# A change to a kernel

A Trainium2 kernel in Tile. Each change is traced through the code before it is run; then its result is given, and at the end why.

## The inputs

From the reference program:

~~~python
D_MODEL = 2048
BATCH = 1
SEQ = 256
DEPTH = 1
HEAD_DIM = 64
N_FOX_HEADS = 16
N_DIL_HEADS = 16
FOX_WIDTH = N_FOX_HEADS * HEAD_DIM
DIL_WIDTH = N_DIL_HEADS * HEAD_DIM
MIX_WIDTH = FOX_WIDTH + DIL_WIDTH
ROPE_THETA = 500000.0
ROPE_DIM = HEAD_DIM // 4
DILATED_PAIRS = ((128, 1), (512, 4), (2048, 16))
Q_BLOCK = 128
PEER_HEADS = 8
PEER_N_KEYS = 128
PEER_N_EXPERTS = PEER_N_KEYS * PEER_N_KEYS
PEER_KEY_DIM = 256
PEER_HALF = PEER_KEY_DIM // 2
PEER_TOPK = 16
PEER_TOKEN_BLOCK = 128
RMS_EPS = 1e-6
IN_COLS = 3 * FOX_WIDTH + N_FOX_HEADS + 3 * DIL_WIDTH
PLE_DIM = 256
D_CONV = D_MODEL // 2
CONV_K = 3
D_REC = D_MODEL // 2
HG_HEAD_DIM = 128
HG_HEADS = D_REC // HG_HEAD_DIM
HG_VDIM = D_REC // HG_HEADS
CHUNK = 64
EPS = 1e-6
LB_FLOOR = 1e-30
IN_SPLITS = [D_CONV, D_CONV, D_CONV, D_CONV,
             D_REC, D_REC, D_REC, D_REC,
             D_MODEL, D_MODEL]
IN_COLS_2 = sum(IN_SPLITS)
_drawn_inputs = setup_inputs
def setup_inputs(seed=0):
    out = dict(first_inputs(seed))
    for name, value in second_inputs(seed + 1).items():
        if name != "x":
            out[name + "_2"] = value
    return out
def setup_inputs(seed=0):
    import zlib
    import numpy as np
    out = dict(_drawn_inputs(seed))
    spreads = {}
    factors = {'fox_out_gain': 4.857,
     'dil_out_gain': 4.738,
     'ffn_norm_gain': 8.0,
     'final_norm_gain': 2.694,
     'norm_mix_g_2': 4.107,
     'hg_norm_g_2': 64.0,
     'ple_norm_g_2': 64.0,
     'final_norm_g_2': 7.724,
     'p_2': 8.0,
     'w_ple_gate_2': 8.0,
     'w_ple_proj_2': 8.0}
    for name, (base, spread) in spreads.items():
        noise = np.random.default_rng([zlib.crc32(name.encode()), seed]).standard_normal(out[name].shape)
        drawn = base * np.exp(spread * noise) if base else spread * noise
        out[name] = __import__('jax').numpy.asarray(drawn.astype(out[name].dtype))
    for name, factor in factors.items():
        out[name] = (out[name] * factor).astype(out[name].dtype)
    return out
~~~

## The kernel

This version passes the check below. Parts that the changes do not touch are left out, as marked.

~~~python
from collections import deque
from contextlib import ExitStack
import concourse.act_sets as act_sets
import concourse.bass as bass
import concourse.tile as tile
from concourse import mybir
from concourse._compat import with_exitstack
F32 = mybir.dt.float32
F32R = mybir.dt.float32r
BF16 = mybir.dt.bfloat16
I32 = mybir.dt.int32
U8 = mybir.dt.uint8
U32 = mybir.dt.uint32
AF = mybir.ActivationFunctionType
OP = mybir.AluOpType
AX = mybir.AxisListType
PSUM = bass.MemoryType.PSUM
DRAM = bass.MemoryType.DRAM
D = 2048
T = 256
EPS = 1e-6
HL = 5
# ... lines 23 to 29 stand in the diff
class Ctx:
    pass
class Stream:
    def __init__(self, k, units):
        self.k, self.units = k, units
        self.raw, self.w, self.done, self.i = {}, {}, 0, 0
    def _half(self, parts=1):
        nc, k = self.k.nc, self.k
        u, i = divmod(self.done, 2)
        if u >= len(self.units):
            return
        self.done += 1
        ap, n = self.units[u]
        if i == 0:
            self.raw = k.p_raw.tile([128, 2080], F32, name="raw", tag="raw")
            for j in range(parts):
                s = slice(j * n // parts, (j + 1) * n // parts)
                nc.sync.dma_start(self.raw[:, s], ap[:, s])
        m = n // 2
        hl = k.p_hl.tile([128, 2, 1040], F32R, name="whl", tag="whl")
        hi, lo, r = hl[:, 0, :m], hl[:, 1, :m], self.raw[:, i * m:(i + 1) * m]
        for s in (slice(0, m // 2), slice(m // 2, m)) if parts > 1 else (slice(0, m),):
            nc.scalar.copy(hi[:, s], r[:, s])
            nc.vector.tensor_sub(lo[:, s], r[:, s], hi[:, s].bitcast(F32))
        self.w.setdefault(u, []).append((hi, lo))
    def next(self):
# ... lines 56 to 58 left out
        return self.w.pop(self.i - 1)
# ... lines 60 to 62 left out
def fm(k, acc, w, act, k0=0, nk=16, part=None):
    ah, al = act
    part = part or (0, nk)
    for j in range(*part):
        hi, lo = w[(j + k0) // 8]
        f = slice((j + k0) % 8 * 128, ((j + k0) % 8 + 1) * 128)
# ... lines 69 to 74 left out
def tm(k, accs, halves, act, kb, first, last, nk=2, n=512, off=0, pitch=None, final=True, toks=(0, 1)):
    ah, al = act
    pitch = pitch or n
    for i, (hi, lo) in enumerate(halves):
        for j in range(nk):
            m = slice(off + j * pitch, off + j * pitch + n)
            kk = kb + i * nk + j
            st, sp = first and i + j == 0, last and i == len(halves) - 1 and j == nk - 1
            for t in toks:
                ts = slice(t * 128, (t + 1) * 128)
# ... lines 85 to 89 left out
def rsqrt(k, out, x, eng=None):
# ... lines 91 to 93 left out
    i = k.p_sm.tile([128, 8], I32, name="rs_i", tag="rs_i")[:, :n]
    a = k.p_sm.tile([128, 8], F32, name="rs_a", tag="rs_a")[:, :n]
    nc.vector.tensor_scalar(i, x.bitcast(I32), 1, None, op0=OP.logical_shift_right)
    nc.vector.tensor_scalar(out.bitcast(I32), i, -1.0, float(0x5F3759DF), op0=OP.mult, op1=OP.add)
    for _ in range(3):
        eng.tensor_mul(a, out, out)
        if eng is nc.vector:
            eng.scalar_tensor_tensor(a, a, -0.5, x, op0=OP.mult, op1=OP.mult)
            eng.scalar_tensor_tensor(out, a, 1.5, out, op0=OP.add, op1=OP.mult)
        else:
            eng.tensor_mul(a, a, x)
            eng.tensor_scalar(a, a, -0.5, 1.5, op0=OP.mult, op1=OP.add)
            eng.tensor_mul(out, out, a)
def bank(k, tag):
    return k.p_ps.tile([128, 512], F32, name=tag, tag=tag)
def exp_ln(k):
    i = [t.name for t in act_sets.SETS].index("natural_log_exp_and_others")
    k.nc.scalar.add_instruction(mybir.InstLoadActFuncSet(
        name=k.nc.get_next_instruction_name(), engine=mybir.EngineType.Activation, ins=[], outs=[],
        act_func_set_id=i))
def after(k, n, f):
    k.due.setdefault(k.tick + n, []).append(f)
def pump(k, n=1):
    for _ in range(n):
        k.tick += 1
        for f in k.due.pop(k.tick, ()):
# ... lines 120 to 125 stand in the diff
def diags(k, r):
    dgs = [k.p_sm.tile([128, 128], F32, name="diag", tag="diag") for t in range(2)]
    for t in range(2):
        k.nc.vector.tensor_scalar_mul(dgs[t], k.ident, r[:, t:t + 1])
    return dgs
def row_bc(k, out, r):
    nc = k.nc
    ps = bank(k, "bg")
    for t, dg in enumerate(r if isinstance(r, list) else diags(k, r)):
        nc.tensor.matmul(ps[:, t * 128:(t + 1) * 128], k.ones, dg, start=True, stop=True)
    nc.vector.tensor_copy(out, ps[:, :256])
def split(k, hi, lo, src, gain=None):
    nc = k.nc
    if gain is None:
        nc.scalar.copy(hi, src)
        nc.vector.tensor_sub(lo, src, hi.bitcast(F32))
    else:
        nc.scalar.mul(hi, src, gain)
        nc.vector.scalar_tensor_tensor(lo, src, gain, hi.bitcast(F32), op0=OP.mult, op1=OP.subtract)
def chunk_T(k, c, gains):
    nc = k.nc
    ah, al = k.act
    for q in range(2):
        ps = bank(k, "bg")
        for e in range(2):
            f = c * 512 + (q * 2 + e) * 128
            for t in range(2):
                nc.tensor.transpose(ps[:, e * 256 + t * 128:e * 256 + (t + 1) * 128],
                                    k.h[:, t, f:f + 128], k.ident)
        for e in range(2):
            kk = c * 4 + q * 2 + e
            split(k, ah[:, kk, :], al[:, kk, :], ps[:, e * 256:(e + 1) * 256], gains[:, kk:kk + 1])
def sumsq_chunk(k, ss, c, toks=(0, 1)):
    nc = k.nc
    for t in toks:
        j = k.p_sm.tile([128, 512], BF16, name="junk", tag="junk", bufs=1)
        s = k.h[:, t, c * 512:(c + 1) * 512]
        nc.scalar.activation(j, s, AF.Square, accum_out=ss[:, t, c:c + 1])
def mean_eps(k, out, ss, n):
    nc = k.nc
    nc.vector.tensor_reduce(out, ss, axis=AX.X, op=OP.add)
    nc.vector.tensor_scalar(out, out, 1.0 / n, EPS, op0=OP.mult, op1=OP.add)
# ... lines 168 to 175 left out
def attention(k, bias, qT, kT, v, mask, on_pair):
    nc = k.nc
    E, ET, OTp = {}, {}, {}
    def s1(h):
        g, e = h // 2, (h % 2) * 64
        ps = bank(k, "bg")
        if bias:
            for i in range(2):
                nc.tensor.matmul(ps[:, :384], bias[1][:, h:h + 1].to_broadcast([16, 128]), bias[0][:, i, :],
                                 start=i == 0, stop=False)
        for t in range(2):
            o = ps[:, :128] if t == 0 else ps[:, 128:384]
            n = 128 * (t + 1)
            nc.tensor.matmul(o, qT[e:e + 64, g, t * 128:(t + 1) * 128], kT[e:e + 64, g, :n],
# ... lines 190 to 192 left out
        for t in range(2):
            s = slice(0, 128) if t == 0 else slice(128, 384)
            nc.vector.tensor_tensor_reduce(lg[:, s], ps[:, s], mask[:, s], 1.0, BIG, op0=OP.add,
                                           op1=OP.min, accum_out=st[:, t:t + 1])
        for t in range(2):
            s = slice(0, 128) if t == 0 else slice(128, 384)
            nc.scalar.activation(lg[:, s], lg[:, s], AF.Exp, bias=st[:, t:t + 1], scale=-1.0,
                                 accum_out=st[:, 2 + t:3 + t])
        nc.vector.reciprocal(st[:, 4:6], st[:, 2:4])
        for t in range(2):
            s = slice(0, 128) if t == 0 else slice(128, 384)
            nc.vector.tensor_scalar_mul(lg[:, s], lg[:, s], st[:, 4 + t:5 + t])
        E[h] = lg
    def s3(h):
        ps = bank(k, "bg")
        e = E.pop(h)
        for b in range(3):
            nc.tensor.transpose(ps[:, b * 128:(b + 1) * 128], e[:, b * 128:(b + 1) * 128], k.ident)
        et = k.p_at.tile([128, 384], F32, name="et", tag="et")
        nc.scalar.copy(et, ps[:, :384])
        ET[h] = et
    def s4(h):
        g, e = h // 2, (h % 2) * 64
        et = ET.pop(h)
        if h % 2 == 0:
            OTp[g] = bank(k, "bg")
# ... lines 219 to 222 left out
        if h % 2:
            on_pair(g, OTp.pop(g))
# ... lines 225 to 232 left out
def phase_attn(k, A):
    nc, st = k.nc, k.stream
    with ExitStack() as ctx:
        p1 = ctx.enter_context(k.tc.tile_pool(name="p1", bufs=1))
        k.p_at = ctx.enter_context(k.tc.tile_pool(name="p_at", bufs=2))
# ... lines 238 to 244 left out
        def x_split(j0, j1):
            for j in range(j0, j1):
                split(k, ah[:, j, :], al[:, j, :], xg[j // 8][:, j % 8, :], k.gn[:, G_ATT + j:G_ATT + j + 1])
# ... lines 248 to 270 left out
        for c in range(2):
            accs = [[bank(k, ("acc", "bg")[c]) for t in range(2)] for s in range(2)]
            for q in range(4):
# ... lines 274 to 280 left out
                if c == 1 and q == 0:
                    nc.scalar.dma_start(fb, A["fb"].to_broadcast([128, 16]))
                    nc.scalar.dma_start(k.cst, A["cst"])
# ... lines 284 to 295 left out
            fv_acc.append(accs)
            if c == 0:
                continue
            for c in range(2):
                for s in range(2):
                    o = c * 520 + s * 260
                    n = min(260, 1024 - o)
                    for t in range(2):
                        acc = fv_acc[c][s][t]
                        nc.scalar.mul(fv[:, t, o:o + n], acc[:, :n], r[:, t:t + 1])
                        if n < 260:
                            nc.vector.scalar_tensor_tensor(zf[:, t, :], acc[:, n:260], r[:, t:t + 1],
                                                           fb, op0=OP.mult, op1=OP.add)
        fz_b = p1.tile([128, 32], F32, name="fz_b")
        def forget():
# ... lines 311 to 313 left out
            nc.vector.scalar_tensor_tensor(a, z, -1.0, z, op0=OP.mult, op1=OP.min)
            nc.scalar.activation(a, a, AF.Exp)
# ... lines 316 to 318 left out
        def forget_sum():
            b = fz_b
            ps = bank(k, "bg")
# ... lines 322 to 324 left out
            nc.scalar.copy(id16, k.ident[:16, :16])
            for o, n in ((0, 128), (128, 256)):
                split(k, cT[:, 0, o:o + n], cT[:, 1, o:o + n], ps[:16, :n])
        k.bg.extend((forget, forget_sum))
# ... lines 329 to 331 left out
        def on_pair(o, sq, goff):
            def f(g, ps):
                split(k, o[0][:, g, :], o[1][:, g, :], ps[:, :256], k.gn[:, goff + g:goff + g + 1])
# ... lines 335 to 341 left out
        for dst, sc in ((fkT, 1.0), (fqT, -0.125)):
            if dst is fqT:
                drain(k)
                k.bg.extend(attention(k, (cT, id16), fqT, fkT, fv, msk[:, M_F:M_F + 384], on_pair(oF, sqF, G_FOX)))
            for g in range(8):
                w = st.next()
                acc = bank(k, "acc")[:, :256]
                fm(k, acc, w, k.act)
                if dst is fkT and g == 0:
                    row_bc(k, Rb, dgs)
                nc.vector.scalar_tensor_tensor(dst[:, g, :], acc, sc, Rb, op0=OP.mult, op1=OP.mult)
                if dst is fkT or g:
                    pump(k)
        cosv = msk[:, M_COS:M_COS + 16].rearrange("p (t f) -> p t f", t=2)
        sinv = msk[:, M_SIN:M_SIN + 16].rearrange("p (t f) -> p t f", t=2)
        for s in range(3):
            for c in range(2):
# ... lines 359 to 364 stand in the diff
                        k.bg.extend(attention(k, None, dqT, dkT, dv, msk[:, M_D:M_D + 384],
                                              on_pair(oD, sqD, G_DIL)))
                    if q < 3:
                        pump(k)
                if s == 2:
                    for t in range(2):
                        nc.scalar.mul(dv[:, t, c * 512:(c + 1) * 512], accs[t], r[:, t:t + 1])
                    pump(k)
                    continue
                rp = k.p_at.tile([128, 2, 512], F32, name="rp", tag="rp", bufs=1)
                for t in range(2):
                    nc.scalar.mul(rp[:, t, :], accs[t], r[:, t:t + 1])
                for t in range(2):
                    hv = rp[:, t, :].rearrange("p (h e) -> p h e", e=64)
                    x1, x2 = hv[:, :, 0:8], hv[:, :, 8:16]
                    cb = cosv[:, t, None, :].to_broadcast([128, 8, 8])
                    sb = sinv[:, t, None, :].to_broadcast([128, 8, 8])
# ... lines 382 to 388 left out
                pump(k)
                def rope_T(rp=rp, c=c, dst=dkT if s == 1 else dqT, sc=1.0 if s == 1 else -0.125):
                    for q in range(2):
                        ps = bank(k, "bg")
                        for e in range(2):
                            for t in range(2):
                                nc.tensor.transpose(ps[:, e * 256 + t * 128:e * 256 + (t + 1) * 128],
                                                    rp[:, t, (q * 2 + e) * 128:(q * 2 + e + 1) * 128], k.ident)
                        nc.scalar.mul(dst[:, c * 4 + q * 2:c * 4 + q * 2 + 2, :].rearrange("p g t -> p (g t)"), ps, sc)
                k.bg.appendleft(rope_T)
        def rms_feat(sq, nm):
            ps = bank(k, "bg")
# ... lines 401 to 404 left out
            nc.vector.tensor_scalar(m, ps[:, :2], 1.0 / 1024, EPS, op0=OP.mult, op1=OP.add)
            o = p1.tile([128, 2], F32, name=nm)
# ... lines 407 to 409 left out
        for half in range(2):
            if half:
                drain(k)
# ... lines 413 to 416 left out
            for c in range(4):
                accs = [bank(k, "acc") for t in range(2)]
                for q in range(2):
                    tm(k, accs, st.next(), o, q * 4, q == 0, q == 1)
                    pump(k, 2)
                for t in range(2):
                    hv = k.h[:, t, c * 512:(c + 1) * 512]
                    nc.vector.scalar_tensor_tensor(hv, accs[t], rr[:, t:t + 1], hv, op0=OP.mult, op1=OP.add)
                if half:
                    sumsq_chunk(k, k.ss, c)
                    k.bg.append(lambda c=c: chunk_T(k, c, k.gn[:, G_FFN:G_FFN + 16]))
def units_peer(A):
    u = [(A["w_pq"][g], 2048) for g in range(16)]
    u += [(A["down"][i], 2048) for i in range(NE)]
    u += [(A["up"][i], 2048) for i in range(NE)]
    return u
# ... lines 433 to 439 stand in the diff
        keys = [pp.tile([128, 8, 128], F32, name="keys", tag="ght%d" % i) for i in range(2)]
        for i in range(2):
# ... lines 442 to 452 stand in the diff
            for t in range(2):
                nc.tensor.matmul(ps[:, t * 128:(t + 1) * 128], qT[:, t * 128:(t + 1) * 128],
                                 keys[g // 8][:, g % 8, :], start=True, stop=True)
            for t in range(2):
                nc.scalar.mul(sct[t][:, g, :], ps[:, t * 128:(t + 1) * 128], r[:, t:t + 1])
        def top16(vals, idx, s, n, between=()):
            between = list(between) + [None] * 5
            w = pw.tile([128, 256], F32, name="tk", tag="tk")[:, :n]
            for f, g in zip((lambda: nc.vector.max(vals[:, 0:8], s),
                             lambda: nc.vector.match_replace(w, vals[:, 0:8], s, -3.0e38),
                             lambda: nc.vector.max_index(idx[:, 0:8], vals[:, 0:8], s),
                             lambda: nc.vector.max(vals[:, 8:16], w),
# ... lines 465 to 468 left out
        def topk(t, h):
            m = {}
            def a(p, between=()):
                if p == 0:
                    m["v"] = pw.tile([128, 2, 16], F32, name="vals", tag="vals")
                    m["i"] = pw.tile([128, 2, 16], U32, name="idx", tag="idx")
                    m["xf"] = pw.tile([128, 2, 16], F32, name="xf", tag="xf")
                top16(m["v"][:, p, :], m["i"][:, p, :], sct[t][:, 2 * h + p, :], 128, between)
                if p == 1:
                    m["cand"] = pw.tile([128, 16, 16], F32, name="cand", tag="cand")
                    nc.gpsimd.tensor_add(m["cand"], m["v"][:, 0, :, None].to_broadcast([128, 16, 16]),
                                         m["v"][:, 1, None, :].to_broadcast([128, 16, 16]))
                    nc.gpsimd.tensor_copy(m["xf"], m["i"])
            def b():
                ci = pw.tile([128, 16], U32, name="ci", tag="ci")
                top16(tv[:, t, h, :], ci, m["cand"].rearrange("p a b -> p (a b)"), 256)
                ab = pw.tile([128, 2, 16], U32, name="ab", tag="ab")
                m["ab"] = pw.tile([128, 2, 16], F32, name="abf", tag="abf")
                nc.vector.tensor_scalar(ab[:, 0, :], ci, 4, None, op0=OP.logical_shift_right)
                nc.vector.tensor_scalar(ab[:, 1, :], ci, 15, None, op0=OP.bitwise_and)
                nc.gpsimd.tensor_copy(m["ab"], ab)
            def c(p):
                o = (i1, i2)[p]
                oh = pw.tile([128, 16, 16], F32, name="oh", tag="oh")
                nc.vector.tensor_tensor(oh, m["ab"][:, p, :, None].to_broadcast([128, 16, 16]),
                                        i16[:, None, :].to_broadcast([128, 16, 16]), op=OP.is_equal)
                nc.gpsimd.tensor_mul(oh, oh, m["xf"][:, p, None, :].to_broadcast([128, 16, 16]))
# ... lines 496 to 504 stand in the diff
                        yield lambda a=a, p=p, c=prev: a(p, (None, (lambda: c(p)) if c else None))
                    yield b
                    prev = c
            yield lambda: prev(0)
# ... lines 509 to 573 stand in the diff
            if g == 0:
                fm(k, acc, w, k.act, part=(0, 12))
                drain(k)
                fm(k, acc, w, k.act, part=(12, 16))
            else:
                fm(k, acc, w, k.act)
            if g == 1:
                ms = k.p_sm.tile([128, 2], F32, name="ms", tag="ms")
                mean_eps(k, ms, k.ss, D)
                rsqrt(k, r, ms)
            if g == 4:
# ... lines 585 to 616 stand in the diff
            w = st.next()
            acc = bank(k, "acc")[:, :256]
            fm(k, acc, w, k.act)
            if i % 4 == 0:
                gh = pw.tile([128, 4, 256], F32, name="ghs", tag="ghs")
            z = pw.tile([128, 256], F32, name="z", tag="z")
            nc.vector.tensor_mul(z, acc, Rb)
# ... lines 624 to 633 stand in the diff
        accs = [[bank(k, "bg" if c < 2 else "acc") for t in range(2)] for c in range(4)]
        ss = k.p_sm.tile([128, 2, 4], F32, name="ss", tag="ss")
        ss2 = k.p_sm.tile([128, 2, 4], F32, name="ss2", tag="ss2")
        k.ss, k.ss2 = ss, ss2
        def add(c):
            for t in range(2):
                hv = k.h[:, t, c * 512:(c + 1) * 512]
# ... lines 641 to 650 stand in the diff
                    for t in range(2):
                        ts = slice(t * 128, (t + 1) * 128)
                        for x, y, last in ((hh, hi, False), (hh, lo, False), (hl, hi, True)):
                            for c in cs:
                                nc.tensor.matmul(accs[2 * s + c][t], x[:, i % 4, ts], y[:, c * 512:(c + 1) * 512],
                                                 start=i == 0 and x is hh and y is hi,
                                                 stop=last and i == NE - 1)
                    if i == NE - 1:
                        add(2 * s + cs[0])
                        if 2 * s + cs[0] == 2:
                            chunk_T(k, 0, k.gfm)
            st.used()
def units_mix(A):
# ... lines 664 to 672 left out
def phase_mix(k, A):
    nc, st = k.nc, k.stream
    with ExitStack() as ctx:
        p3 = ctx.enter_context(k.tc.tile_pool(name="p3", bufs=1))
        pw = ctx.enter_context(k.tc.tile_pool(name="p3w", bufs=2))
# ... lines 678 to 681 left out
        def log1pexp(t, z, bias=None):
# ... lines 683 to 687 left out
            nc.scalar.activation(t, t, AF.Exp, scale=-1.0)
            nc.scalar.activation(t, t, AF.Ln, bias=1.0)
        with ExitStack() as c2:
            ph = c2.enter_context(k.tc.tile_pool(name="ph", bufs=1))
            gf = ph.tile([128, 2048], F32, name="gf", tag="og")
            nc.gpsimd.dma_start(gf, A["g_fin"].to_broadcast([128, 2048]))
            msk = ph.tile([128, 7, 128], U8, name="msk")
            mski = ph.tile([128, 7, 128], I32, name="mski", tag="iv")
# ... lines 696 to 704 left out
            def norms_2():
                m2 = k.p_sm.tile([128, 2], F32, name="ms", tag="ms")
                nc.vector.tensor_reduce(m2, k.ss2, axis=AX.X, op=OP.add)
                nc.gpsimd.tensor_mul(m2, m2, r1)
                nc.gpsimd.tensor_mul(m2, m2, r1)
                nc.gpsimd.tensor_scalar(m2, m2, 1.0 / D, EPS, op0=OP.mult, op1=OP.add)
                rsqrt(k, rr, m2)
                nc.gpsimd.tensor_mul(rr, rr, r1)
            def scale(t):
                nc.gpsimd.tensor_scalar(k.h[:, t, :], k.h[:, t, :], r1[:, t:t + 1], None, op0=OP.mult)
            def gain(c):
                cs = slice(c * 512, (c + 1) * 512)
# ... lines 717 to 719 left out
            def bounds():
# ... lines 721 to 724 left out
                nc.scalar.activation(e0, e0, AF.Exp)
                nc.vector.reciprocal(e1, e0)
# ... lines 727 to 729 left out
                nc.vector.tensor_scalar(lb[:, 1, :], lb[:, 0, :], -1.0, 1.0, op0=OP.mult, op1=OP.add)
                nc.scalar.activation(lb[:, 2, :], lb[:, 1, :], AF.Ln)
                nc.vector.tensor_scalar(lb[:, 3, :], lb[:, 0, :], 1e-30, float(2.0 ** 50), op0=OP.max, op1=OP.mult)
# ... lines 733 to 735 left out
            def og_silu(t, cs):
                sg = pw.tile([128, 512], F32, name="sgo", tag="sgo")
                log1pexp(sg, ogs[0][:, t, cs])
                nc.vector.scalar_tensor_tensor(sg, ogs[0][:, t, cs], 0.0, sg, op0=OP.min, op1=OP.subtract)
                nc.scalar.activation(sg, sg, AF.Exp)
# ... lines 741 to 751 left out
            def io_evac(c, accs):
                cs = slice((c % 2) * 512, (c % 2 + 1) * 512)
                if c == 2:
                    ogs.append(ph.tile([128, 2, 1024], F32, name="og", tag="og"))
# ... lines 756 to 759 left out
            for c in range(4):
                accs = [bank(k, "acc") for t in range(2)]
                if c == 3:
                    dgs = diags(k, rr)
                for q in range(4):
# ... lines 765 to 769 left out
                    pump(k)
# ... lines 771 to 778 left out
            def q_a(p):
                t = pw.tile([128, 2, 256], F32, name="tq", tag="tq", bufs=1)
                log1pexp(t, qs[p])
                after(k, 1, lambda: q_b(p, t))
            def q_b(p, t):
                nc.vector.scalar_tensor_tensor(t, qs[p], 0.0, t, op0=OP.min, op1=OP.subtract)
                nc.scalar.activation(t, t, AF.Exp)
                nc.gpsimd.tensor_mul(qs[p], qs[p], t)
            def f_a(p):
                t = pw.tile([128, 2, 256], F32, name="tf", tag="tf", bufs=1)
# ... lines 789 to 796 left out
            def f_c(p, t):
                u = pw.tile([128, 2, 256], F32, name="tu", tag="tq", bufs=1)
                hs = (2 * p, 2 * p + 1)
                for i, h in enumerate(hs):
                    nc.vector.tensor_scalar(L[p][:, i, :], t[:, i, :], lb[:, 2, h:h + 1], lb[:, 3, h:h + 1],
                                            op0=OP.add, op1=OP.max)
                    nc.scalar.activation(kk[p][:, i, :], kk[p][:, i, :], AF.Exp, bias=lb[:, 2, h:h + 1])
                log1pexp(u, t, [lb[:, 4, h:h + 1] for h in hs])
                after(k, 1, lambda: nc.gpsimd.tensor_add(L[p], L[p], u))
            pend = [None]
            def diag(p):
                ps = bank(k, "bg")
                for i in range(2):
                    for t in range(2):
                        ts = slice(t * 128, (t + 1) * 128)
                        nc.tensor.matmul(ps[:, i * 256 + t * 128:i * 256 + (t + 1) * 128], kk[p][:, i, ts],
                                         qs[p][:, i, ts], start=True, stop=True)
                nc.vector.tensor_mul(aT[:, :, 0:2, :], ps.rearrange("p (i b t) -> p i b t", i=2, b=2),
                                     k.ident[:, None, None, :].to_broadcast([128, 2, 2, 128]))
            def level(p, l):
# ... lines 817 to 820 left out
                nc.scalar.activation(Q[:, :, 1, :], P[:, :, 1, :], AF.Exp)
# ... lines 822 to 824 left out
                else:
                    nc.scalar.activation(K[:, :, 0, :], Sv[:, :, 0, :], AF.Exp)
                nc.vector.tensor_mul(Q[:, :, 1, :], Q[:, :, 1, :], q[:, :, 1, :])
                if l < 7:
                    nb = 256 // m
                    nc.gpsimd.tensor_add(Sv[:, :, 0, :], Sv[:, :, 0, :],
                                         P[:, :, 1, m - 1:m].to_broadcast([128, nb, m]))
                    nc.gpsimd.tensor_add(P[:, :, 1, :], P[:, :, 1, :],
                                         P[:, :, 0, m - 1:m].to_broadcast([128, nb, m]))
                if l:
                    nc.gpsimd.tensor_mul(K[:, :, 0, :], K[:, :, 0, :], kv[:, :, 0, :])
            def prod(l):
                ps = bank(k, "bg")
                Qf, Kf = QK[0][l % 2], QK[1][l % 2]
                if l < 7:
                    for i in range(2):
                        for t in range(2):
                            ts = slice(t * 128, (t + 1) * 128)
                            nc.tensor.matmul(ps[:, i * 256 + t * 128:i * 256 + (t + 1) * 128], Kf[:, i, ts],
                                             Qf[:, i, ts], start=True, stop=True)
                    nc.vector.copy_predicated(aT[:, :, 0:2, :],
                                              msk[:, l, None, None, :].to_broadcast([128, 2, 2, 128]),
                                              ps.rearrange("p (i b t) -> p i b t", i=2, b=2))
                else:
# ... lines 849 to 851 left out
                    nc.scalar.copy(aT[:, :, 2, :], ps[:, :256].rearrange("p (i t) -> p i t", i=2))
# ... lines 853 to 862 left out
            def out(p):
                ps = bank(k, "bg")
                for i in range(2):
                    h = 2 * p + i
                    hs = slice(h * 128, (h + 1) * 128)
                    o = ps[:, i * 256:(i + 1) * 256]
                    nc.tensor.matmul(o[:, :128], aT[:, i, 0, :], iv[:, 0, hs], start=True, stop=True)
                    nc.tensor.matmul(o[:, 128:256], aT[:, i, 2, :], iv[:, 0, hs], start=True, stop=False)
                    nc.tensor.matmul(o[:, 128:256], aT[:, i, 1, :], iv[:, 1, hs], start=False, stop=True)
                s = k.p_sm.tile([128, 8], F32, name="hs", tag="hs")
                for j in range(4):
                    x = k.p_sm.tile([128, 512], BF16, name="junk", tag="junk", bufs=1)
                    nc.scalar.activation(x[:, :128], ps[:, j * 128:(j + 1) * 128], AF.Square,
                                         accum_out=s[:, j:j + 1])
                nc.vector.tensor_scalar(s[:, 0:4], s[:, 0:4], 1.0 / 128, EPS, op0=OP.mult, op1=OP.add)
                rsqrt(k, s[:, 4:8], s[:, 0:4])
                after(k, 1, lambda: out_b(p, ps, s))
            def out_b(p, ps, s):
                y = pw.tile([128, 2, 2, 128], F32, name="yh", tag="yh", bufs=1)
                for i in range(2):
                    for t in range(2):
                        j = i * 2 + t
                        nc.vector.scalar_tensor_tensor(
                            y[:, i, t, :], ps[:, j * 128:(j + 1) * 128], s[:, 4 + j:5 + j],
                            ogs[0][:, t, (2 * p + i) * 128:(2 * p + i + 1) * 128], op0=OP.mult, op1=OP.mult)
                after(k, 1, lambda: yT(p, y))
            def yT(p, y):
                ps = bank(k, "bg")
                for i in range(2):
                    for t in range(2):
                        j = i * 2 + t
                        nc.tensor.transpose(ps[:, j * 128:(j + 1) * 128], y[:, i, t, :], k.ident)
                hi = p3.tile([128, 2, 256], F32R, name="yb0", tag="qs%d" % p)
                lo = p3.tile([128, 2, 256], F32R, name="yb1", tag="kk%d" % p)
                for i in range(2):
                    h = 2 * p + i
                    split(k, hi[:, i, :], lo[:, i, :], ps[:, i * 256:(i + 1) * 256],
                          k.gn[:, G_HG + h:G_HG + h + 1])
                    yb[0][h], yb[1][h] = hi[:, i, :], lo[:, i, :]
            for h in range(8):
                p, i = divmod(h, 2)
# ... lines 904 to 906 left out
                for dst in (qs[p], L[p]):
                    w = st.next()
                    acc = bank(k, "acc")[:, :256]
                    fm(k, acc, w, k.act)
                    nc.vector.tensor_mul(dst[:, i, :], acc, Rb)
                    if i == 1:
                        after(k, 1, lambda p=p, f=q_a if dst is qs[p] else f_a: f(p))
                    if i == 1 and dst is L[p]:
                        k.bg.extend([lambda: None] * (7 if p == 0 else 0))
                        k.bg.extend([lambda p=p, l=l: step(p, l) for l in range(8)])
                    pump(k)
            k.bg.append(lambda: step(4, 0))
            def silu_a(z, y, g):
                t = pw.tile([128, 256], F32, name="sg", tag="sgo")
                log1pexp(t, z)
                after(k, 1, lambda: silu_b(z, y, g, t))
            def silu_b(z, y, g, t):
                nc.vector.scalar_tensor_tensor(t, z, 0.0, t, op0=OP.min, op1=OP.subtract)
                nc.scalar.activation(t, t, AF.Exp)
                nc.gpsimd.tensor_mul(y, y, z)
                def end():
                    nc.vector.tensor_mul(y, y, t)
                    split(k, ya[0][:, g, :], ya[1][:, g, :], y)
                after(k, 1, end)
            for g in range(8):
                z = []
                for s in range(4):
                    w = st.next()
                    acc = bank(k, "acc")[:, :256]
                    fm(k, acc, w, k.act)
                    zt = pw.tile([128, 258], F32, name="cv%d" % s, tag="cv%d" % s, bufs=1 + (s == 3))
                    nc.vector.tensor_mul(zt[:, 2:258], acc, Rb)
                    z.append(zt)
                    if s == 1:
# ... lines 941 to 943 left out
                        y = pw.tile([128, 256], F32, name="cvy", tag="cvy")
                        def conv(u=u, y=y, g=g):
                            cw = [k.gn[:, G_CONV + i * 8 + g:G_CONV + i * 8 + g + 1] for i in range(3)]
                            nc.vector.tensor_scalar_mul(y, u[:, 0:256], cw[0])
                            nc.vector.scalar_tensor_tensor(y, u[:, 1:257], cw[1], y, op0=OP.mult, op1=OP.add)
                            nc.vector.scalar_tensor_tensor(y, u[:, 2:258], cw[2], y, op0=OP.mult, op1=OP.add)
# ... lines 950 to 954 left out
                    pump(k)
            drain(k)
        with ExitStack() as c2:
            ph = c2.enter_context(k.tc.tile_pool(name="ph2", bufs=1))
            mT = [ph.tile([128, 16, 256], F32R, name="mT%d" % i, tag="mT%d" % i) for i in range(2)]
            pT = pw.tile([128, 2, 256], F32, name="pT", tag="tq", bufs=1)
            nc.scalar.dma_start(pT, A["pT"])
            pTs = [ph.tile([128, 2, 256], F32R, name="pTs%d" % i) for i in range(2)]
            split(k, pTs[0], pTs[1], pT)
            for j in range(16):
                gt = pw.tile([128, 2, 256], F32, name="gt", tag="sgo")
                for s in range(2):
                    w = st.next()
                    acc = bank(k, "acc")[:, :256]
                    fm(k, acc, w, k.act)
                    z = gt[:, s, :]
# ... lines 971 to 973 left out
                for s in range(2):
                    acc = bank(k, "acc")[:, :256]
                    fm(k, acc, w, (ya, yb)[s], k0=8 * s, nk=8)
                    nc.vector.tensor_mul(gt[:, s, :], gt[:, s, :], acc)
                nc.gpsimd.tensor_add(gt[:, 0, :], gt[:, 0, :], gt[:, 1, :])
                split(k, mT[0][:, j, :], mT[1][:, j, :], gt[:, 0, :])
            ss = k.p_sm.tile([128, 2, 4], F32, name="ss", tag="ss")
            for c in range(4):
                accs = [bank(k, "acc") for t in range(2)]
                for q in range(4):
                    tm(k, accs, st.next(), mT, q * 4, q == 0, q == 3)
                    pump(k)
# ... lines 986 to 989 left out
                k.bg.append(lambda c=c: chunk_T(k, c, k.gn[:, G_PLE:G_PLE + 16]))
# ... lines 991 to 995 left out
            nc.gpsimd.dma_start(gl, A["g_fin2"].to_broadcast([128, 2048]))
            pr = [p3.tile([128, 2048], F32, name="pr", tag="ya%d" % i) for i in range(2)]
            for u in range(2):
                w = st.next()
                for c in range(2):
                    accs = [bank(k, "acc") for t in range(2)]
                    tm(k, accs, w[c:c + 1], pTs, 0, True, True, final=c == 1)
                    for t in range(2):
                        o = (u * 2 + c) * 512
                        nc.scalar.copy(pr[t][:, o:o + 512], accs[t])
                    pump(k)
            drain(k)
            ss = k.p_sm.tile([128, 2, 4], F32, name="ss", tag="ss")
            r4 = [p3.tile([128, 1], F32, name="r4_%d" % t) for t in range(2)]
            def pg_evac(c, accs, t):
                cs = slice(c * 512, (c + 1) * 512)
                hv = k.h[:, t, cs]
                g = pw.tile([128, 512], F32, name="pg", tag="sgo")
# ... lines 1014 to 1023 left out
            def scale_out(t):
                for c in range(4):
                    cs = slice(c * 512, (c + 1) * 512)
                    hv = k.h[:, t, cs]
                    if c == 3:
                        nc.vector.scalar_tensor_tensor(hv, hv, r4[t], gl[:, cs], op0=OP.mult, op1=OP.mult)
# ... lines 1030 to 1034 left out
            for c in range(4):
                accs = [bank(k, "acc") for t in range(2)]
# ... lines 1037 to 1051 left out
def block_kernel(ctx: ExitStack, tc: tile.TileContext, A, stages=(1, 2, 3)):
# ... lines 1053 to 1055 left out
    k.nc, k.tc, k.bg, k.due, k.tick = nc, tc, deque(), {}, 0
    pc = ctx.enter_context(tc.tile_pool(name="pc", bufs=1))
    k.p_raw = ctx.enter_context(tc.tile_pool(name="p_raw", bufs=3))
    k.p_hl = ctx.enter_context(tc.tile_pool(name="p_hl", bufs=HL))
    k.p_sm = ctx.enter_context(tc.tile_pool(name="p_sm", bufs=2))
    k.p_ps = ctx.enter_context(tc.tile_pool(name="p_ps", bufs=4, space=PSUM))
    k.p_dr = ctx.enter_context(tc.tile_pool(name="p_dr", bufs=1, space=DRAM))
    k.cst = pc.tile([128, C_END], F32, name="cst")
    k.gn = pc.tile([128, G_END], F32, name="gn")
    nc.scalar.dma_start(k.gn, A["gns"])
    if 1 not in stages:
        nc.scalar.dma_start(k.cst, A["cst"])
    exp_ln(k)
    k.gfm = pc.tile([128, 16], F32, name="gfm")
    nc.vector.tensor_mul(k.gfm, k.gn[:, G_FIN:G_FIN + 16], k.gn[:, G_MIX:G_MIX + 16])
    k.ident = k.cst[:, C_ID:C_ID + 128]
# ... lines 1072 to 1077 stand in the diff
        if s in stages:
            units += f(A)
    k.stream = Stream(k, units)
    hio = A["hio"].rearrange("(t p) d -> p t d", p=128) if "hio" in A else None
    if 1 in stages:
        with ExitStack() as c1:
            k.p_ot = c1.enter_context(tc.tile_pool(name="p_ot", bufs=1))
            phase_attn(k, A)
    else:
        nc.scalar.dma_start(k.h, hio)
        k.ss = k.p_sm.tile([128, 2, 4], F32, name="ss", tag="ss")
        k.ss2 = k.p_sm.tile([128, 2, 4], F32, name="ss2", tag="ss2")
# ... lines 1090 to 1098 left out
def layout(x):
# ... lines 1100 to 1132 left out
    a["w_gg"] = fmw(w[:, 8192:12288]).reshape(2, 16, 128, 2048).transpose(1, 0, 2, 3)
    a["w_ab"] = np.concatenate([fmw(f("w_a_out_2")[0]), fmw(f("w_b_out_2")[0])], axis=2)
    a["w_o"] = tmw(f("w_o_2")[0])
    a["w_pg"] = tmw(f("w_ple_gate_2")[0])
    a["w_pp"] = (f("w_ple_proj_2")[0].reshape(2, 128, 2, 2, 512).transpose(2, 1, 3, 0, 4)
                 .reshape(2, 128, 2048))
    a["pT"] = f("p_2")[0, 0].T.reshape(2, 128, 256).transpose(1, 0, 2)
    a["g_fin"] = f("final_norm_gain")[None]
    a["g_fin2"] = f("final_norm_g_2")[None]
    a["gns"] = np.concatenate(
        [col(f("attn_norm_gain")), col(f("fox_out_gain")), col(f("dil_out_gain")), col(f("ffn_norm_gain")),
         col(f("final_norm_gain")), col(f("norm_mix_g_2")), col(f("ple_norm_g_2")),
         f("conv_w_2")[0].reshape(3, 8, 128).transpose(2, 0, 1).reshape(128, 24), col(f("lb_param_2")), col(f("hg_norm_g_2"))], axis=1)
# ... lines 1146 to 1155 stand in the diff
        am[:, M_F + o:M_F + o + n] = np.where(d >= 0, 0.0, BIG)
        cnt = ((d >= 0) & (d <= 128)) * 1.0 + ((d >= 0) & (d % 4 == 0)) + ((d >= 0) & (d % 16 == 0))
        am[:, M_D + o:M_D + o + n] = np.where(cnt > 0, -np.log(np.maximum(cnt, 1.0)), BIG)
    inv = np.float32(500000.0) ** (-np.arange(0, 16, 2, dtype=np.float32) / np.float32(16))
    ang = np.arange(256, dtype=np.float32)[:, None] * inv[None, :].astype(np.float32)
    am[:, M_COS:M_COS + 16] = np.cos(ang).reshape(2, 128, 8).transpose(1, 0, 2).reshape(128, 16)
    am[:, M_SIN:M_SIN + 16] = np.sin(ang).reshape(2, 128, 8).transpose(1, 0, 2).reshape(128, 16)
    a["cst"] = c
    a["amask"] = am
    hm = np.zeros((128, 7, 128), np.int32)
    for l in range(7):
        m = 1 << l
        hm[:, l] = (q // (2 * m) == j // (2 * m)) & (q // m % 2 == 0) & (j // m % 2 == 1)
# ... lines 1169 to 1182 left out
~~~

## The check

Each version is built for the chip and then run in the instruction-level simulator with its race detector on. The run must end, and the outputs must be finite and agree with the reference within bounds. A version can fail by a data race, a semaphore race, a deadlock, NaN or inf, wrong values, a read of memory that it has not written, or a refusal by the build. The simulator fills memory that was never written with NaN and refuses most reads of bytes that still belong to an earlier tile. Tile gives a tile its slot at its first write; tiles of one tag take their slots in the order in which the code first writes them, while other ready work may be reordered; a deadlock over slots is found when the kernel is built.

## Change 1, to the kernel above

~~~diff
--- before.py
+++ after.py
@@ -23,7 +23,7 @@
 BIG = 1e30
 NE = 128
 LN2_50 = 34.657359027997264
-C_ID, C_IOTA, C_TRI, C_ONE, C_I16, C_END = (0, 128, 256, 384, 512, 528)
+C_ID, C_TRI, C_ONE, C_I16, C_PI, C_END = (0, 128, 256, 384, 400, 401)
 M_F, M_D, M_COS, M_SIN, M_END = (0, 384, 768, 784, 800)
 G_ATT, G_FOX, G_DIL, G_FFN, G_FIN, G_MIX, G_PLE, G_CONV, G_LB, G_HG, G_END = (
     0, 16, 24, 32, 48, 64, 80, 96, 120, 128, 136)
@@ -120,6 +120,12 @@
             f()
         if k.bg:
             k.bg.popleft()()
+def zero_gates(k):
+    if k.zeroed < 16:
+        t, c = divmod(k.zeroed, 8)
+        k.nc.scalar.dma_start(k.G[t].rearrange("(c p r n) o -> c p r (n o)", c=8, p=128, r=8)[c],
+                              k.zero[:, None, :].to_broadcast([128, 8, 256]))
+        k.zeroed += 1
 def drain(k):
     while k.bg or k.due:
         pump(k)
@@ -359,6 +365,7 @@
                 accs = [bank(k, "acc") for t in range(2)]
                 for q in range(4):
                     tm(k, accs, st.next(), k.act, q * 4, q == 0, q == 3)
+                    zero_gates(k)
                     if s == 2 and c == 0 and q == 2:
                         drain(k)
                         oD = [p1.tile([128, 8, 256], F32R, name="oD%d" % i, tag=("qkA", "qkB")[i]) for i in range(2)]
@@ -433,7 +440,6 @@
 def phase_peer(k, A):
     nc, st = k.nc, k.stream
     gh_d = k.p_dr.tile([32, 128, 1024], F32, name="gh_d")
-    g_d = k.p_dr.tile([16, 128, 2048], F32, name="g_d")
     with ExitStack() as ctx:
         pp = ctx.enter_context(k.tc.tile_pool(name="pp", bufs=1))
         pw = ctx.enter_context(k.tc.tile_pool(name="pw", bufs=2))
@@ -442,11 +448,10 @@
             nc.scalar.dma_start(keys[i], A["keysT"][:, 8 * i:8 * i + 8, :])
         r = pp.tile([128, 2], F32, name="r_p")
         Rb = pp.tile([128, 256], F32, name="R_p")
-        sct = [pp.tile([128, 16, 128], F32, name="sc", tag="gt%d" % t) for t in range(2)]
+        sct = [pp.tile([128, 16, 128], F32, name="sc", tag="sc%d" % t) for t in range(2)]
         tv = pp.tile([128, 2, 8, 16], F32, name="tv")
         i1 = pp.tile([128, 2, 8, 16], F32, name="i1")
         i2 = pp.tile([128, 2, 8, 16], F32, name="i2")
-        iota = k.cst[:, C_IOTA:C_IOTA + 128]
         i16 = k.cst[:, C_I16:C_I16 + 16]
         def scores(g, qT):
             ps = bank(k, "bg")
@@ -496,9 +501,9 @@
                 after(k, 2, lambda o=o, oh=oh: nc.vector.tensor_reduce(
                     o[:, t, h, :], oh, axis=AX.X, op=OP.add))
             return a, b, c
-        def topk_steps():
+        def topk_steps(heads):
             prev = None
-            for h in range(8):
+            for h in heads:
                 for t in range(2):
                     a, b, c = topk(t, h)
                     for p in range(2):
@@ -509,65 +514,29 @@
             yield lambda: prev(1)
             yield lambda: None
             yield lambda: None
-        slot = {}
-        def gates():
-            tvf = tv.rearrange("p t h s -> p (t h) s")
-            mx = pw.tile([128, 16], F32, name="mx", tag="mx")
-            nc.vector.tensor_reduce(mx, tvf, axis=AX.X, op=OP.max)
-            nc.vector.tensor_sub(tvf, tvf, mx[:, :, None].to_broadcast([128, 16, 16]))
-            nc.scalar.activation(tvf, tvf, AF.Exp)
-            nc.vector.tensor_reduce(mx, tvf, axis=AX.X, op=OP.add)
-            rc = pw.tile([128, 16], F32, name="rc", tag="mx")
-            nc.vector.reciprocal(rc, mx)
-            nc.vector.tensor_mul(tvf, tvf, rc[:, :, None].to_broadcast([128, 16, 16]))
-        def to_slots():
-            for nm, src in (("i1", i1), ("i2", i2), ("g", tv)):
-                ps = bank(k, "bg")
-                for t in range(2):
-                    nc.tensor.transpose(ps[:, t * 128:(t + 1) * 128],
-                                        src[:, t, :, :].rearrange("p h s -> p (h s)"), k.ident)
-                if nm == "g":
-                    o = pp.tile([128, 2, 256], F32R, name="sl_g")
-                    split(k, o[:, 0, :], o[:, 1, :], ps[:, :256])
-                else:
-                    o = pp.tile([128, 256], F32, name="sl_" + nm)
-                    nc.scalar.copy(o, ps[:, :256])
-                slot[nm] = o
-        gst = {}
-        hot = {}
-        def onehots(q):
-            for j in range(4):
-                t = 4 * q + j
-                a = pw.tile([128, 128], F32R, name="oa", tag="oa", bufs=12)
-                b = pw.tile([128, 2, 128], F32R, name="ob", tag="ob", bufs=12)
-                nc.gpsimd.tensor_scalar(a, iota, slot["i1"][:, t:t + 1], None, op0=OP.is_equal)
-                if j == 3:
-                    for e in range(2):
-                        nc.gpsimd.tensor_scalar(b[:, e, :], iota, slot["i2"][:, t:t + 1],
-                                                slot["g"][:, e, t:t + 1].bitcast(F32),
-                                                op0=OP.is_equal, op1=OP.mult)
-                else:
-                    nc.vector.scalar_tensor_tensor(
-                        b, iota[:, None, :].to_broadcast([128, 2, 128]), slot["i2"][:, t:t + 1],
-                        slot["g"][:, :, t:t + 1].bitcast(F32).to_broadcast([128, 2, 128]),
-                        op0=OP.is_equal, op1=OP.mult)
-                hot[t] = (a, b)
-        def scatter(q):
-            if q % 4 == 0:
-                gst[q // 4] = pw.tile([128, 128, 16], F32, name="gst", tag="gst")
-            ps = [bank(k, "bg") for _ in range(2)]
-            for j in range(4):
-                a, b = hot.pop(4 * q + j)
-                nc.tensor.matmul(ps[j // 2][:, (j % 2) * 256:(j % 2 + 1) * 256], a,
-                                 b.rearrange("p e i -> p (e i)"), start=True, stop=True)
-            for j in range(2):
-                j0 = (q % 4) * 4 + 2 * j
-                v = ps[j].rearrange("p (j e i) -> p e i j", j=2, e=2)
-                o = gst[q // 4][:, :, j0:j0 + 2]
-                nc.scalar.copy(o, v[:, 0])
-                nc.vector.tensor_add(o, o, v[:, 1])
-            if q % 4 == 3:
-                nc.scalar.dma_start(g_d[q // 4], gst.pop(q // 4).rearrange("p i t -> p (i t)"))
+        gate = pp.tile([128, 2, 8, 16], F32, name="gate")
+        dst = pp.tile([128, 2, 8, 16], I32, name="dst")
+        def gates(heads):
+            hs = slice(heads[0], heads[-1] + 1)
+            n = len(heads)
+            for t in range(2):
+                v, g = tv[:, t, hs, :], gate[:, t, hs, :]
+                mx = pw.tile([128, 8], F32, name="mx", tag="mx")[:, :n]
+                nc.vector.tensor_sub(g, v, v[:, :, 0:1].to_broadcast([128, n, 16]))
+                nc.scalar.activation(g, g, AF.Exp)
+                nc.vector.tensor_reduce(mx, g, axis=AX.X, op=OP.add)
+                nc.vector.reciprocal(mx, mx)
+                nc.vector.tensor_mul(g, g, mx[:, :, None].to_broadcast([128, n, 16]))
+                e = pw.tile([128, 8, 16], F32, name="ef", tag="ef")[:, :n]
+                nc.vector.scalar_tensor_tensor(e, i2[:, t, hs, :], 128.0, i1[:, t, hs, :], op0=OP.mult, op1=OP.add)
+                nc.vector.tensor_scalar(dst[:, t, hs, :], e, 128.0, k.cst[:, C_PI:C_PI + 1], op0=OP.mult, op1=OP.add)
+        def scatter(h, s):
+            for t in range(2):
+                nc.gpsimd.indirect_dma_start(
+                    out=k.G[t], out_offset=bass.IndirectOffsetOnAxis(ap=dst[:, t, h, s:s + 1], axis=0),
+                    in_=gate[:, t, h, s:s + 1], in_offset=None, bounds_check=16384 * 128 - 1,
+                    oob_is_err=True, compute_op=OP.add)
+        sc = deque()
         for g in range(16):
             w = st.next()
             acc = bank(k, "acc")[:, :256]
@@ -585,32 +554,29 @@
                 row_bc(k, Rb, r)
             qT = pw.tile([128, 256], F32, name="qT", tag="qT")
             nc.scalar.copy(qT, acc)
-            pump(k)
-            k.bg.append(lambda g=g, qT=qT: scores(g, qT))
-        drain(k)
-        k.bg.extend(topk_steps())
-        k.bg.append(gates)
-        k.bg.append(to_slots)
-        k.bg.append(lambda: onehots(0))
-        k.bg.append(lambda: onehots(1))
-        for q in range(64):
-            k.bg.append(lambda q=q: (scatter(q), onehots(q + 2) if q < 62 else None))
+            pump(k, 1 if g < 2 else 3)
+            k.bg.appendleft(lambda g=g, qT=qT: scores(g, qT))
+            if g in (7, 15):
+                heads = range(4) if g == 7 else range(4, 8)
+                k.bg.extend(topk_steps(heads))
+                k.bg.append(lambda heads=heads: gates(heads))
+                k.bg.append(lambda heads=heads: sc.extend(
+                    lambda h=h, s=s: scatter(h, s) for h in heads for s in range(16)))
         Hs, Gs = {}, {}
         def load_g(j):
-            gt = pp.tile([128, 16, 128], F32, name="gt", tag="gt%d" % (j % 2))
-            nc.gpsimd.dma_start(gt, g_d[:, :, j * 128:(j + 1) * 128].rearrange("g p x -> p g x"))
+            gt = pp.tile([128, 2, 4, 128], F32, name="gt", tag="gt%d" % (j % 2))
+            for t in range(2):
+                nc.scalar.dma_start(gt[:, t], k.G[t].rearrange("(i p t) o -> p i (t o)", p=128, t=128)[:, 4 * j:4 * j + 4])
             Gs[j] = gt
         def make_h(j):
-            ght = pp.tile([128, 4, 256], F32, name="ght", tag="ght%d" % (j % 2))
-            nc.gpsimd.dma_start(ght.rearrange("p a t -> p (a t)"), gh_d[j])
-            gt = Gs[j // 2].rearrange("p g (i t) -> p i g t", t=16)[:, (j % 2) * 4:(j % 2) * 4 + 4]
-            hs = pw.tile([128, 2, 4, 256], F32R, name="hs", tag="gst")
+            ght = pp.tile([128, 4, 2, 128], F32, name="ght", tag="ght%d" % (j % 2))
+            nc.scalar.dma_start(ght.rearrange("p a s t -> p (a s t)"), gh_d[j])
+            hs = pw.tile([128, 2, 4, 256], F32R, name="hs", tag="hs")
             hh, hl = hs[:, 0], hs[:, 1]
-            for a in range(4):
-                g4 = ght[:, a, :].rearrange("p (g t) -> p g t", t=16)
-                nc.vector.tensor_mul(g4, g4, gt[:, a])
-            nc.scalar.copy(hh, ght)
-            nc.vector.tensor_sub(hl, ght, hh.bitcast(F32))
+            nc.vector.tensor_mul(ght, ght, Gs.pop(j).rearrange("p s a t -> p a s t"))
+            g4 = ght.rearrange("p a s t -> p a (s t)")
+            nc.scalar.copy(hh, g4)
+            nc.vector.tensor_sub(hl, g4, hh.bitcast(F32))
             Hs[j] = (hh, hl)
         gh = None
         for i in range(NE):
@@ -624,10 +590,14 @@
             nc.scalar.activation(gh[:, i % 4, :], z, AF.Gelu_apprx_tanh)
             if i % 4 == 3:
                 nc.scalar.dma_start(gh_d[i // 4], gh.rearrange("p a t -> p (a t)"))
-            pump(k)
+            pump(k, 2 if i % 2 else 1)
+            for _ in range(min(2, len(sc))):
+                sc.popleft()()
             if i == NE - 6:
                 drain(k)
+                assert not sc
                 load_g(0)
+                load_g(1)
             if i == NE - 2:
                 make_h(0)
         assert not k.bg
@@ -641,10 +611,10 @@
                 nc.vector.tensor_add(hv, hv, accs[c][t])
         for i in range(NE):
             j = i // 4
-            if i % 8 == 0 and j // 2 + 1 < 16:
-                load_g(j // 2 + 1)
             if i % 4 == 1 and j + 1 < 32:
                 make_h(j + 1)
+                if j + 2 < 32:
+                    load_g(j + 2)
             hh, hl = Hs[j]
             for s, (hi, lo) in enumerate(st.next()):
                 for cs in ((0, 1),) if i < NE - 1 else ((0,), (1,)):
@@ -1072,6 +1042,9 @@
     k.ones = k.cst[:, C_ONE:C_ONE + 128]
     k.tri = k.cst[:, C_TRI:C_TRI + 128]
     k.h = pc.tile([128, 2, 2048], F32, name="h")
+    k.zero, k.zeroed = pc.tile([128, 256], F32, name="zero"), 0
+    nc.gpsimd.memset(k.zero, 0.0)
+    k.G = [k.p_dr.tile([128 * 128 * 128, 1], F32, name="G%d" % t) for t in range(2)]
     k.act = [pc.tile([128, 16, 256], F32R, name="act%d" % i) for i in range(2)]
     units = []
     for s, f in ((1, units_attn), (2, units_peer), (3, units_mix)):
@@ -1146,10 +1119,10 @@
     q, j = np.arange(128)[:, None], np.arange(128)[None, :]
     c = np.zeros((128, C_END), np.float32)
     c[:, C_ID:C_ID + 128] = np.eye(128)
-    c[:, C_IOTA:C_IOTA + 128] = j
     c[:, C_TRI:C_TRI + 128] = q <= j
     c[:, C_ONE:C_ONE + 128] = 1
     c[:, C_I16:C_I16 + 16] = np.arange(16)
+    c[:, C_PI:C_PI + 1] = q
     am = np.zeros((128, M_END), np.float32)
     for t, (o, n) in enumerate(((0, 128), (128, 256))):
         d = (t * 128 + q) - np.arange(n)[None, :]
~~~

### Trace

1. The diff hunk by hunk.
- Constants: C_IOTA is dropped, C_I16 moves to 384, C_PI is column 400, C_END is 401.
- `zero_gates`: 16 DMAs on the ACT queue from `k.zero` into DRAM `k.G[t]`; the attention loop over s, c, q calls it.
- `phase_peer`: `g_d` goes; `sct` gets its own tags `sc0`/`sc1`; `iota` goes; `topk_steps` takes heads.
- `to_slots`, `onehots` and the matmul scatter go; `gate`, `dst`, `gates(heads)`, an indirect accumulating DMA `scatter(h, s)` and the deque `sc` arrive.
- Query loop: 3 pumps from g = 2, scores by `appendleft`, top-k queued at g = 7 and 15.
- `load_g`/`make_h`: new layouts, ACT queue, tag `hs` for `gst`.
- NE loop: 1 or 2 pumps, two scatters per trip; the up loop loads two groups ahead.
- `block_kernel`: `k.zero`, memset, `k.G`; `layout`: the C_PI column.

2. Constants. C_ID 0–127, C_TRI 128–255, C_ONE 256–383, C_I16 384–399, C_PI 400: no overlap. `layout` writes each through its name, and `c[:, C_PI:C_PI + 1] = q` holds the partition number. `k.cst` is loaded in attention at `c == 1 and q == 0`, long before `gates`. Both printed uses of C_IOTA are removed.

3. Is all of G zeroed? 2097152 / (8·128·8) = 256, so the view is [8, 128, 8, 256] and `[c]` is [128, 8, 256], matching the broadcast source. Calls: 3·2·4 = 24. `divmod(k.zeroed, 8)` covers t = 0, 1 and c = 0..7 in the first 16, and the rest do nothing. `k.zero` is memset beforehand. A repeating DMA source is allowed by the Trainium skill (DMA page); the destination names each element once. A run without stage 1 would leave G unwritten, but the default stages are (1, 2, 3). Closed for that run.

4. Do the two G tiles share one slot? Names are G0 and G1 without a tag; `pTs%d` in a bufs=1 pool has the same form and both of those tiles are live together, so name-keyed tags are consistent with working code.

5. Index layout. The old path put i1 on the partition, i2 on the expert group. The new `e` is i2·128 + i1, and dst is e·128 + partition. The maximum is 16383·128 + 127 = 2097151, below 2^24, so fp32 arithmetic is exact, and it equals `bounds_check`. The read view `(i p t) o -> p i (t o)` gives i = i2, p = i1, t = token. They agree. C_PI is a [128, 1] fp32 pointer scalar beside an immediate, which VectorE takes.

6. Gates. `top16` fills `tv` with max into 0:8, then max of the replaced copy into 8:16, so element 0 is the maximum and subtracting `v[:, :, 0:1]` equals the old reduce-max. The Exp sum has 16 terms, the first equal to 1, so the reciprocal is finite. Shapes are [128, 4, 16] and [128, 4].

7. Are i1 and i2 complete when `gates` runs? `prev(1)` at tick n sets its reduce due at n+2. Two None steps take n+1 and n+2, `pump` runs due work before bg, and `gates` comes at n+3. Scores pushed on the left only add ticks. The two-slot `oh` also has room: c(0) at n, c(1) at n+1, b at n+2, the next c(0) at n+3, after the first reduce was written. Closed.

8. Are the scores ready for each batch? At g = 1 `r` is written before that trip's pump runs scores(0). At g = 7 `appendleft` puts scores(7) ahead of the top-k steps, so heads 0–3 have sct 0..7. At g = 15 scores(15) is at the left again, before everything of batch two. qT has two slots and scores(g) runs during trip g+1. Closed.

9. Does `assert not sc` hold? A batch is 8·3 + 4 + 2 = 30 steps. Trips 8..15 give 24 pumps, 8 of them scores(7)..scores(14), so 16 steps of batch one run and 14 remain. Then the queue is 1 + 14 + 30 = 45. The NE loop pumps 3 per two trips: 15 are done at i = 9, where the first 64 scatters enter; 45 at i = 29, where the other 64 enter. With 2 popped per trip from i = 9, 128 take 64 trips and end at i = 72, before i = 122. `sc` is never empty in between: 42 are gone at i = 29 before the second 64 are used. Both asserts hold. The generator of lambdas binds h and s by default arguments.

10. Scatter collisions. Within one DMA the 128 indices differ in their low part, the partition, so none repeats. The skill's DMA page warns that a repeated index in one DMA keeps one addend; that case is absent. Two heads of one token may pick the same expert, in different DMAs. The same page says an accumulate beside another access of its bytes loses a write unless the earlier semaphore was awaited. Here every scatter names the whole tile `k.G[t]` as `out`, and so do zeroing and loading by views of it, so Tile's overlap tracking has WAW and RAW edges to wait on. How the indirect write's footprint is recorded lies in the builder; nothing printed narrows it. The call is on GpSimd, where accumulate and indirect belong, with fp32 on both sides, so no cast.

11. `load_g` and slots. `gt[:, t]` is [128, 4, 128] and the DRAM slice [128, 4, 128]. Loads 0 and 1 come at i = 122, after all scatters in code. make_h(0) pops 0. At i = 1: make_h(1), then load_g(2) in slot 0, whose reader make_h(0) is already written. Middle, j = 15: make_h(16), load_g(17) into the slot of 15, read earlier. Last: j = 29 loads 31, j = 30 makes 31. `hs` has two slots; hs j+1 replaces j−1, whose last matmul was in the preceding trip group. No slot cycle.

12. `make_h`. ght is [p, a, s, t] and gt rearranges p s a t to p a s t, both [128, 4, 2, 128], three free dims. ght receives 1024 contiguous words of gh_d[j] in (a, token) order, and token = s·128 + t. `g4` is [128, 4, 256], matching hh. Correct.

13. May ACT stall for ever? load_g waits in ACT's queue for the scatters. Those depend on gate and dst, from ACT Exp and DVE work issued earlier in code. Nothing they need comes later on ACT. Only delay results.

14. Space. Peer phase: sc 16 + gt 8 KiB against the old 16; oa/ob 18 KiB and slots 4 KiB go; gate, dst, ef add 3 KiB: net smaller. pc grows by 1024 − 480 = 544 bytes in every phase, with cst padded to a multiple of 32 bytes; the attention and mix totals cannot be formed because allocation lines are left out. Growth is small.

15. Forecast. No certain fault remains. The riskiest new access is the repeated accumulate into G across heads; `out=k.G[t]` as a whole tile and distinct `C_PI` tokens within each DMA close it. Residual doubt is builder acceptance of the indirect accumulate and its dependency footprint, and the 544 bytes. A pass is the likeliest result.

Verdict before the run: it passes the check (chance of passing: 77 in 100).

### Result

The version passed the check. It also gave the right result on a Trainium2 chip.

## Why change 1 passed

A near version deadlocked:

~~~text
DeadlockException: Deadlock detected!
Tile sc_4010 (needed by I-4175, InstActivation from kernel.py::462) is waiting for a slot of tag 'sc' (without tag= or offset=, a tile's tag is its name) of pool 'pp' (bufs=1); all of that tag's slots are held by sc_4009.
Tile raw_4376 (needed by I-4377, InstDMACopy from kernel.py::47) is waiting for a slot of tag 'raw' (without tag= or offset=, a tile's tag is its name) of pool 'p_raw' (bufs=3); all of that tag's slots are held by raw_4176, raw_4240, raw_4304.
If the tiles on a line above must be live at the same time, raise bufs= for their tag or give some of them another tag.
  line 1152, in kernel: with tile.TileContext(nc) as tc:
~~~

From that version to this one:

~~~diff
--- before.py
+++ after.py
@@ -449,5 +449,5 @@
         r = pp.tile([128, 2], F32, name="r_p")
         Rb = pp.tile([128, 256], F32, name="R_p")
-        sct = [pp.tile([128, 16, 128], F32, name="sc") for t in range(2)]
+        sct = [pp.tile([128, 16, 128], F32, name="sc", tag="sc%d" % t) for t in range(2)]
         tv = pp.tile([128, 2, 8, 16], F32, name="tv")
         i1 = pp.tile([128, 2, 8, 16], F32, name="i1")
~~~

The easiest place to break is the slot of the two score tiles. The parent gave them `tag="gt%d" % t`, one slot each. The parent's later `gt` tiles already shared those tags; the change leaves them to the new `gt` tiles and gives `sct` tags of its own, `tag="sc%d" % t`.

The near version differs only by that argument. By the message, a tile's tag is then its name, so both tiles share tag `sc` in pool `pp` with bufs=1. `scores(0)` writes `sct[0]` and then `sct[1]` in one loop. The message has `sc_4010`, needed by an InstActivation, waiting while `sc_4009` holds the slot; that instruction is likely the `nc.scalar.mul(sct[t][:, g, :], ...)` for t = 1. `sct[0]` cannot be released: later `scores` calls write it and `top16` reads it until the last head, and those calls also write `sct[1]`. The `raw` line is likely the consequence, with the weight stream stopping behind the stalled scores.

The deciding rule comes from the message: tiles live at once need separate slots. With `sc0` and `sc1` each tile has one. The 128 scatters, also new, are used up at i = 72, before `drain` and `assert not sc` at i = 122.

The trace in hindsight. Step 1 recorded the tags `sc0`/`sc1`, and step 4 applied the name-as-tag rule to G0 and G1, but no step put that rule to `sct`, where the near version fails. The counts in steps 9 and 11 recompute: 30 steps per batch, 45 queued, scatters finished at i = 72. Step 10 left the footprint of the accumulating DMA to the builder; the pass shows the build accepts it with no race found, and the chip run gave the right result. Step 14 left the space total open because allocation lines are left out; the build settles that it fits.

To carry over. When a change moves several same-named tiles that are live together off a shared tag in a bufs=1 pool, check that each one has its own tag or distinct name.
